# A change to a kernel

A Trainium2 kernel in raw Bass. Each change is traced through the code before it is run; then its result is given, and at the end why.

## The inputs

From the reference program:

~~~python
D_MODEL = 1024
BATCH = 1
SEQ = 256
DEPTH = 1
EPS = 1e-6
NEG_INF = -1e30
DN_HEADS = 4
DN_DK = 128
DN_DV = 128
DN_KEY_W = DN_HEADS * DN_DK
DN_VAL_W = DN_HEADS * DN_DV
DN_CONV = 4
DN_CHUNK = 64
N_DIR = 2
DA_GROUPS = ((128, 1), (512, 4), (2048, 16))
DA_HEADS = 4
DA_HD = 128
DA_W = len(DA_GROUPS) * DA_HEADS * DA_HD
RP_BUCKETS = 32
RP_MAX_DIST = 1024
PEER_HEADS = 8
PEER_NKEYS = 128
PEER_QDIM = 256
PEER_TOPK = 16
PEER_EXPERTS = PEER_NKEYS * PEER_NKEYS
PEER_TOKEN_BLOCK = 128
IN_WIDTHS = (DN_KEY_W, DN_KEY_W, DN_VAL_W, DN_VAL_W, N_DIR * DN_HEADS, N_DIR * DN_HEADS,
             DA_W, DA_W, DA_W, D_MODEL, D_MODEL)
DEPTH_2 = 2
N_MIXERS = 2
N_NSA_LAYERS = (DEPTH_2 + 1) // 2
N_HGRN_LAYERS = DEPTH_2 // 2
NSA_HEADS = 16
NSA_KV_GROUPS = 4
NSA_GROUP_SIZE = NSA_HEADS // NSA_KV_GROUPS
NSA_HEAD_DIM = D_MODEL // NSA_HEADS
NSA_Q_DIM = NSA_HEADS * NSA_HEAD_DIM
NSA_KV_DIM = NSA_KV_GROUPS * NSA_HEAD_DIM
CMP_BLOCK = 32
CMP_STRIDE = 16
SEL_BLOCK = 64
def setup_inputs(seed=0):
    out = dict(first_inputs(seed))
    for name, value in second_inputs(seed + 1).items():
        if name != "x":
            out[name + "_2"] = value
    return out
def setup_inputs(seed=0):
    import zlib
    import numpy as np
    out = dict(_drawn_inputs(seed))
    spreads = {}
    factors = {'dn_out_norm': 3.255,
     'ada_b_2': 3.428,
     'norm_g_2': 6.272,
     'nsa_q_gain_2': 8.0,
     'nsa_k_gain_2': 8.0,
     'nsa_cmp_pe_2': 8.0,
     'hgrn_lower_bounds_2': 8.0,
     'hgrn_out_gain_2': 8.0}
    for name, (base, spread) in spreads.items():
        noise = np.random.default_rng([zlib.crc32(name.encode()), seed]).standard_normal(out[name].shape)
        drawn = base * np.exp(spread * noise) if base else spread * noise
        out[name] = jnp.asarray(drawn.astype(out[name].dtype))
    for name, factor in factors.items():
        out[name] = (out[name] * factor).astype(out[name].dtype)
    return out
~~~

## The kernel

This version passes the check below. Parts that the changes do not touch are left out, as marked.

~~~python
from contextlib import ExitStack
import numpy as np
import concourse.bass as bass
from concourse import mybir
from concourse.alu_op_type import AluOpType as ALU
F32 = mybir.dt.float32
BF16 = mybir.dt.bfloat16
U32 = mybir.dt.uint32
F32R = mybir.dt.float32r
ACT = mybir.ActivationFunctionType
AX = mybir.AxisListType
P = 128
T = 256
NT = T // P
D = 1024
KD = D // P
# ... lines 17 to 19 left out
SLOTS = 3
SLOTW = KD * 512
C_ID, C_FLIP, C_ONES, C_UP, C_LO = (i * P for i in range(5))
# ... lines 23 to 25 left out
C_EPS = C_LL + LEVELS * P
C_IOTA = C_EPS + 1
# ... lines 28 to 50 left out
    cst = np.zeros((P, C_ALL), np.float32)
# ... lines 52 to 58 left out
        pair = (p[:, None] // (2 * b) == p[None, :] // (2 * b))
# ... lines 60 to 68 left out
    for g, (side, step) in enumerate(DILATIONS):
# ... lines 70 to 78 left out
    def link(ins):
        count[0] += 1
        ins.then_inc(sem, 1)
        eng.wait_ge(sem, count[0])
# ... lines 83 to 97 left out
        self.plan = []
        self.issued = 0
        self.taken = 0
# ... lines 101 to 106 left out
    def load(self, sp, upto):
        for n in range(self.issued, min(upto, len(self.plan))):
            if n >= SLOTS:
                sp.wait_ge(self.used, n - SLOTS + 1)
            src, k, width = self.plan[n]
            sp.dma_start(self.view(n, k, width), src).then_inc(self.loaded[n % SLOTS], 16)
            self.issued = n + 1
    def take(self, pe):
        n = self.taken
        self.taken = n + 1
        pe.wait_ge(self.loaded[n % SLOTS], 16 * (n // SLOTS + 1))
        _, k, width = self.plan[n]
        return self.view(n, k, width)
    def free(self, pe, made, n):
        pe.wait_ge(made, n)
        pe.sem_inc(self.used, 1)
class Stage:
    number = 0
    def __init__(self, S, name):
        Stage.number += 1
        self.S, self.nc, self.name, self.ctx, self.sems = S, S.nc, f"{name}{Stage.number}", ExitStack(), []
    def sb(self, name, shape, dt=F32):
        return self.ctx.enter_context(self.nc.sbuf_tensor(f"{self.name}_{name}", shape, dt))
    def sem(self, name):
        s = self.nc.alloc_semaphore(f"{self.name}_{name}")
        self.sems.append(s)
        return s
    def __enter__(self):
        return self
    def __exit__(self, kind, value, trace):
        if kind is None:
            if self.sems:
                self.nc.clear_and_free_semaphores(self.sems)
                self.nc.all_engine_barrier()
            self.ctx.close()
# ... lines 142 to 159 left out
        turned, made, copied, filled, stored = (st.sem(n) for n in (
            "turned", "vectors_made", "copied", "ones_row", "vectors_stored"))
# ... lines 162 to 213 left out
class Conditioning:
    def __init__(self, S, st, which, banks, column_bank):
        self.S, self.which, self.banks, self.cb = S, which, banks, column_bank
        self.row = st.sb("ada_row", [P, 2, P])
        self.made, self.moved, self.turned, self.taken = (st.sem(n) for n in (
            "ada_row_made", "ada_row_moved", "ada_row_turned", "ada_columns_taken"))
        self.stored = [st.sem(f"ada_gate_stored{i}") for i in range(2)]
    @staticmethod
    def plan(S, n):
        for c in range(6):
            S.w.add(S.dram["ada_w_2"][n // 2, n % 2][:, c * 512:(c + 1) * 512], 512)
    def tensor(self, pe, first=0, end=None):
        S, nc = self.S, self.S.nc
        first_of_group = S.cst[:, C_ID:C_ID + P].rearrange("p (g s) -> p g s", g=4)[:, :, 0]
        def turn(i, c):
# ... lines 229 to 249 left out
    def scalar(self, act, first=0, end=None):
        S = self.S
        total = 6 * len(self.which)
        for i in range(first, total if end is None else end):
            n, c = self.which[i // 6], i % 6
            act.wait_ge(self.made, i + 1)
            if i >= 2 and (i - 2) % 6 < 4:
                act.wait_ge(self.turned, (i - 2) // 6 * 4 + (i - 2) % 6 + 1)
            elif i >= 2:
                act.wait_ge(self.stored[i % 2], 16 * ((i - 2) // 6 + 1))
            act.activation(self.row[:, i % 2, :], S.ps[:, self.banks[i % 2], 0:P], ACT.Copy).then_inc(self.moved, 1)
            if c >= 4:
                act.wait_ge(self.moved, i + 1)
                act.dma_start(S.gate_rows[n, (c - 4) * 512:(c - 3) * 512].rearrange("(g n) -> g n", g=4),
                              self.row[0:97:32, i % 2, :]).then_inc(self.stored[i % 2], 16)
            if c == 4:
                act.wait_ge(self.turned, 4 * (i // 6 + 1))
                act.activation(S.ada_cols[:, n, :], S.ps[:, self.cb, 0:16], ACT.Copy).then_inc(self.taken, 1)
        if end in (None, total):
            for q in self.stored:
                act.wait_ge(q, 16 * len(self.which))
def condition(S, n):
    with Stage(S, "ada") as st:
        work = Conditioning(S, st, (n,), (0, 1), 2)
        with S.nc.Block() as block:
            @block.sync
            def _(sp):
                S.w.load(sp, S.w.taken + 6 + SLOTS)
            @block.scalar
            def _(act):
                work.scalar(act)
# ... lines 281 to 287 stand in the diff
        sq = st.sb("square", [P, D])
        ss = st.sb("sumsq", [P, NT])
        rs = st.sb("rstd", [P, NT])
        gr = st.sb("gain_row", [P, D])
        mod = st.sb("shift_scale", [P, 2 * KD])
        gate_in = st.sem("gate_in")
        shift = None
        if ada is not None:
# ... lines 296 to 301 stand in the diff
                if token_gain is not None:
                    sp.dma_start(gr[:, :], token_gain.partition_broadcast(P)).then_inc(row_in, 16)
# ... lines 304 to 310 stand in the diff
                    if a:
                        act.wait_ge(summed, a)
# ... lines 313 to 318 stand in the diff
                if ada is not None:
                    link(nc.vector.tensor_tensor(mod[:, :], S.ada_cols[:, ada, :], S.col[:, COL_ADA + ada * 24:COL_ADA + ada * 24 + 2 * KD], ALU.add))
                    link(nc.vector.tensor_scalar(gain, gain, 1.0, None, ALU.add))
                    link(nc.vector.tensor_tensor(gain, gain, S.col[:, COL_NG + ada * KD:COL_NG + (ada + 1) * KD], ALU.mult))
                dve.wait_ge(summed, NT)
                nc.vector.tensor_scalar(ss[:, :], ss[:, :], 1.0 / D, EPS, ALU.mult, ALU.add).then_inc(meaned, 1)
# ... lines 325 to 328 left out
                if token_gain is not None:
                    dve.wait_ge(row_in, 16)
                    dve.wait_ge(scaled, NT)
                    for a in range(NT):
                        nc.vector.tensor_tensor(keep[:, a, :], xn[:, a, :], gr[:, :], ALU.mult).then_inc(moved, 1)
                if turn:
                    for a in range(NT):
                        for half in range(2):
# ... lines 337 to 341 left out
                            if shift is None:
                                nc.vector.tensor_tensor(dst, src, g, ALU.mult).then_inc(moved, 1)
                            else:
                                s = shift[:, 4 * half:4 * half + 4].rearrange("p (k o) -> p k o", o=1).to_broadcast(wide)
                                link(nc.vector.tensor_tensor(dst, src, g, ALU.mult))
                                nc.vector.tensor_tensor(dst, dst, s, ALU.add).then_inc(moved, 1)
                if ada is not None:
                    dve.wait_ge(row_in, 16)
                    dve.wait_ge(gate_in, 16)
# ... lines 351 to 356 stand in the diff
                        for k in range(KD):
                            last = nc.tensor.transpose(S.ps[:, 2 * a + k // 4, (k % 4) * P:(k % 4 + 1) * P],
                                                       xn[:, a, k * P:(k + 1) * P], S.cst[:, C_ID:C_ID + P])
                            if k % 4 == 3:
                                last.then_inc(turned, 1)
def project(S, lhs, units, on_act=(), on_dve=(), pads=()):
# ... lines 363 to 366 left out
    with Stage(S, "project") as st:
# ... lines 368 to 371 left out
        made, act_moved, dve_moved, chain, padded = (st.sem(n) for n in ("made", "act_moved", "dve_moved", "chain", "padded"))
# ... lines 373 to 384 left out
        with nc.Block() as block:
# ... lines 386 to 389 left out
            def _(pe):
# ... lines 391 to 393 left out
                def free():
                    nonlocal used
                    if used and with_parts:
                        pe.wait_ge(made, used)
                        if b == 1:
                            pe.sem_inc(S.w.used, 1)
                        pe.sem_inc(spent, 1)
                    elif used:
                        S.w.free(pe, made, used)
                    used = 0
# ... lines 404 to 413 left out
                for u in units:
# ... lines 415 to 418 left out
                    fresh = w is None
# ... lines 420 to 461 left out
            def _(dve):
# ... lines 463 to 465 left out
                def split_block(b):
# ... lines 467 to 469 left out
                    dve.wait_ge(S.w.loaded[n % SLOTS], 16 * (n // SLOTS + 1))
                    if b >= 3:
                        dve.wait_ge(spent, b - 1)
                    for h in range(2):
                        part = half(h, k * width)
                        high_part(nc, high[:, part], w[:, part]).then_inc(masked, 1)
                        dve.wait_ge(masked, 2 * b + h - 1)
                        low_part(nc.vector, low[:, part], w[:, part], high[:, part]).then_inc(split_made, 1)
# ... lines 478 to 494 left out
def copy_units(dests):
    def mover(dst, act):
        def move(eng, bank, link):
            n = dst.free_size()
            src = bank[:, 0:n]
            if len(dst.shape) == 3:
                src = src.rearrange("p (a b) -> p a b", a=dst.shape[1])
            return eng.activation(dst, src, ACT.Copy) if act else eng.tensor_copy(dst, src)
        return move
    on_act = {i: mover(d, True) for i, d in enumerate(dests) if i % 2 == 0}
    on_dve = {i: mover(d, False) for i, d in enumerate(dests) if i % 2 == 1}
    return on_act, on_dve
NH = 4
HD = 128
def plan_mix(S):
    w_in = S.dram["w_in"][0]
    for c in range(4):
# ... lines 512 to 517 stand in the diff
    S.w.add(S.dram["w_branch_da"][0], 1024)
    for c in range(4):
        S.w.add(w_in[:, 6672 + c * 512:6672 + (c + 1) * 512], 512)
    for c in range(2):
        S.w.add(S.dram["w_out"][0][:, c * 512:(c + 1) * 512], 512)
def deltanet_inputs(S, x, z, ab, q, k, v):
    nc = S.nc
    with Stage(S, "conv") as st:
        y = st.sb("convolved", [P, 12, T])
        sq = st.sb("squares", [P, 8, T])
        chain, convolved, activated, squared, summed, rooted, inverted = (st.sem(n) for n in (
            "chain", "convolved", "activated", "squared", "summed", "rooted", "inverted"))
        norm = S.ps[:, 0:4, :].rearrange("p b (h t) -> p (b h) t", h=2)
        work = Conditioning(S, st, (0,), (4, 5), 6)
        with nc.Block() as block:
# ... lines 533 to 536 left out
            def _(dve):
# ... lines 538 to 554 left out
                for half, dst in ((0, q), (1, k)):
                    dve.wait_ge(rooted, half + 1)
                    part = sq[:, 4 * half:4 * half + 4, :]
# ... lines 558 to 587 left out
def deltanet(S, ab, q, k, v, o):
# ... lines 589 to 592 left out
    with Stage(S, "delta") as st:
# ... lines 594 to 610 left out
        lt = st.sb("lmat", [P, 4, NH, P])
        tm = st.sb("inverse", [P, 4, NH, P])
# ... lines 613 to 618 stand in the diff
                 "sig", "state_rows", "pool_chain", "sigb", "gexp", "g_rows")
        s = {n: st.sem(n) for n in names}
# ... lines 621 to 628 left out
        with nc.Block() as block:
            @block.sync
# ... lines 631 to 637 stand in the diff
                act.wait_ge(s["chain"], 1)
                link(act.activation(scr[:, 0, :], tmp[:, :, :].rearrange("p a c -> p (a c)"), ACT.Abs))
                link(act.activation(scr[:, 0, :], scr[:, 0, :], ACT.Exp, scale=-1.0))
                link(act.activation(scr[:, 1, :], scr[:, 0, :], ACT.Ln, bias=S.cst[:, C_ONES:C_ONES + 1]))
                act.wait_ge(s["in_ab"], 32)
# ... lines 643 to 653 stand in the diff
                    act.wait_ge(s["rows_read"], n + 1)
                    act.activation(dec[:, n, :, :], dec[:, n, :, :], ACT.Exp).then_inc(s["gexp"], 1)
                for n in range(4 * LEVELS):
# ... lines 657 to 659 left out
                    act.activation(pr[:, n % 2, :, :], bank(n % 2), ACT.Copy).then_inc(s["prod_read"], 1)
            @block.vector
            def _(dve):
# ... lines 663 to 687 left out
                nc.vector.tensor_tensor(dg[:, :, :, :], last_g[:, :, :, :], gc[:, :, :, :], ALU.subtract).then_inc(s["g_rows"], 1)
# ... lines 689 to 691 left out
                for n in range(4):
                    dve.wait_ge(s["turned"], n + 1)
                    dst = (kt if n < 2 else vt)[:, n % 2, :, :]
                    nc.vector.tensor_copy(dst, bank(4 + n % 2)).then_inc(s["turned_read"], 1)
# ... lines 696 to 712 left out
                for level in range(LEVELS):
                    for n, (r, a) in enumerate(GROUPS):
# ... lines 715 to 717 left out
                        nc.vector.tensor_tensor(tm[:, n, :, :], tm[:, n, :, :], bank(b), ALU.subtract).then_inc(s["upd_read"], 1)
                        nc.vector.tensor_tensor(tt[:, n, :, :], tt[:, n, :, :], bank(b + 1), ALU.subtract).then_inc(s["upd_read"], 1)
# ... lines 720 to 739 left out
                for r, n in enumerate(SECOND):
                    dve.wait_ge(s["s_made"], r + 3)
                    nc.vector.tensor_tensor(dec[:, n, :, :], dec[:, n, :, :], bank(6 + r), ALU.subtract).then_inc(s["s_read"], 1)
                for a in range(NT):
                    dve.wait_ge(s["o_made"], a + 1)
                    nc.vector.tensor_copy(o[:, a, :, :], bank(a)).then_inc(s["turned_read"], 1)
# ... lines 746 to 754 left out
                        nc.gpsimd.tensor_tensor(mk[:, i % 2, :, :], lt[:, n, :, :], wide(S.cst[:, c:c + P]), ALU.mult).then_inc(s["masked"], 1)
            @block.tensor
# ... lines 757 to 762 stand in the diff
                    mm(S.ps[:, 6, r * 8:r * 8 + 8], tri, g[:, r, :, :].rearrange("p a h -> p (a h)")).then_inc(s["gcum_made"], 1)
                for n, (r, a) in enumerate(GROUPS):
# ... lines 765 to 770 stand in the diff
                    a = n % 2
                    for h in range(NH):
                        src = (k if n < 2 else v)[:, h, a * P:(a + 1) * P]
                        last = nc.tensor.transpose(bank(4 + n % 2)[:, h, :], src, S.cst[:, C_ID:C_ID + P])
# ... lines 775 to 800 left out
                def second(i):
# ... lines 802 to 850 left out
def head_norm_gate_turn(S, o, z, gain, nh, dst):
    nc = S.nc
    with Stage(S, "headnorm") as st:
# ... lines 854 to 856 left out
        gain_in, squared, summed, rooted, ready, turned, moved, chain = (st.sem(n) for n in (
# ... lines 858 to 905 left out
        scored, maxed, exped, turned, copied, valued, normed, chain, flipped, moved = (st.sem(n) for n in (
            "scored", "maxed", "exped", "turned", "copied", "valued", "normed", "chain", "flipped", "moved"))
# ... lines 908 to 924 left out
                def score(i):
                    a, h = unit[i]
                    if a == 0:
                        pe.wait_ge(hank_in[h], 3 * 16)
                    if i >= 2:
                        pe.wait_ge(exped, i - 1)
                    for g in range(3):
                        out = scores(i)[:, g * T:(g + 1) * T]
                        nc.tensor.matmul(out, aq[:, g * NH + h, a * P:(a + 1) * P], ak[:, g * NH + h, :], start=True, stop=False)
                        last = nc.tensor.matmul(out, S.cst[:, C_FLIP:C_FLIP + P],
                                                hank[:, g * NH + h, P - a * P:P - a * P + T], start=False, stop=True)
                    last.then_inc(scored, 1)
# ... lines 937 to 996 left out
def transpose_model(S, src, dst):
    nc = S.nc
    with Stage(S, "turn") as st:
        turned, moved = st.sem("turned"), st.sem("moved")
# ... lines 1001 to 1016 left out
def run_mix(S):
    nc, W = S.nc, S.w
    with ExitStack() as ctx:
        def sb(name, shape):
            return ctx.enter_context(nc.sbuf_tensor(name, shape, F32))
        norm_stage(S, S.col[:, COL_MIX:COL_MIX + KD])
        odT = sb("o_dn_t", [P, NH, T])
        with ExitStack() as inner:
            def sbi(name, shape):
                return inner.enter_context(nc.sbuf_tensor(name, shape, F32))
# ... lines 1027 to 1029 left out
            with nc.sbuf_tensor("conv_in", [P, 12, T + 3], F32) as x:
# ... lines 1031 to 1042 left out
            with nc.sbuf_tensor("o_dn", [P, NT, NH, HD], F32) as o:
# ... lines 1044 to 1046 left out
        with ExitStack() as inner:
            def sbi(name, shape):
                return inner.enter_context(nc.sbuf_tensor(name, shape, F32))
# ... lines 1050 to 1074 left out
        gates = sb("gates", [P, NT, 2 * D])
# ... lines 1076 to 1078 left out
        units, on_act = [], {}
# ... lines 1080 to 1097 left out
def out_projection(S, gate=None):
    units, on_dve = [], {}
    with ExitStack() as ctx:
        tmp = ctx.enter_context(S.nc.sbuf_tensor(f"gated{S.w.taken}", [P, 4, 512], F32)) if gate is not None else None
        for c in range(2):
            units += [("token", 0), ("token", 1), "next"]
            for a in range(NT):
                def add(eng, bank, link, a=a, c=c):
                    part = S.h[:, a, c * 512:(c + 1) * 512]
# ... lines 1107 to 1112 left out
PH = 8
TOPK = 16
NKEYS = 128
PICKS = PH * TOPK
LOT = 8
# ... lines 1118 to 1195 stand in the diff
                    for c in range(2):
                        last = nc.tensor.matmul(S.ps[:, 2 * a + c, :], diag[:, t % 4, :], v_rows(t)[:, c * BANK:(c + 1) * BANK],
                                                start=(i == 0), stop=(i == PICKS - 1))
# ... lines 1199 to 1219 stand in the diff
            def _(dve):
                link = linker(dve, chain)
                done = [0]
                def settle(n):
                    done[0] += n
                    dve.wait_ge(batch, done[0])
                def top16(rows, values, index, n):
                    for r in range(n):
                        nc.vector.max(values[:, r, 0:8], rows[:, r, :]).then_inc(batch, 1)
                    settle(n)
                    yield
                    for r in range(n):
                        nc.vector.max_index(index[:, r, 0:8], values[:, r, 0:8], rows[:, r, :]).then_inc(batch, 1)
                    settle(n)
                    yield
                    for r in range(n):
                        nc.vector.match_replace(rows[:, r, :], values[:, r, 0:8], rows[:, r, :], -3e38).then_inc(batch, 1)
                    settle(n)
                    yield
                    for r in range(n):
                        nc.vector.max(values[:, r, 8:16], rows[:, r, :]).then_inc(batch, 1)
                    settle(n)
                    yield
                    for r in range(n):
# ... lines 1244 to 1310 stand in the diff
                    nc.vector.tensor_tensor(S.h[:, a, :], S.h[:, a, :], S.ps[:, 2 * a:2 * a + 2, :].rearrange("p c n -> p (c n)"),
# ... lines 1312 to 1329 stand in the diff
O_KC, O_VC, O_KS, O_VS, O_KW, O_VW, O_GL = (D + i * KG * DH for i in range(7))
def plan_nsa(S):
    w = S.dram["nsa_w_in_2"][0]
# ... lines 1333 to 1337 left out
def nsa_prepare(S, x, qT, kT, kcT, VC, hank, hank_in):
    nc = S.nc
    NHQ = QH + 2 * KG
    with Stage(S, "nsa_prep") as st:
# ... lines 1342 to 1355 left out
        gain_in, rows_in, w_in, zeroed, gained, squared, summed, rooted, ready, turned, moved, chain, hidden, pe_read, acted, kc_made, kc_sq, kc_sum, kc_root, kc_ready, kc_turned, vc_made = (
            st.sem(n) for n in ("gains_in", "pe_rows_in", "compress_w_in", "zeroed", "gained", "squared", "summed", "rooted", "ready", "turned", "moved",
# ... lines 1358 to 1370 left out
        with nc.Block() as block:
# ... lines 1372 to 1407 left out
            def _(dve):
                link = linker(dve, chain)
                def move(i):
                    a, t = jobs[i]
                    dve.wait_ge(turned, i + 1)
                    dst, ix, c = turns[t]
                    d = dst[0:DH, ix[0]:ix[0] + 4, a * P:(a + 1) * P] if dst is qT else dst[0:DH, ix[0], :, a * P:(a + 1) * P]
                    nc.vector.tensor_copy(d, S.ps[0:DH, i % 6, :].rearrange("p (h t) -> p h t", h=4)).then_inc(moved, 1)
# ... lines 1416 to 1425 left out
                for (lo, c, n), gain in zip(parts, (0, 2, 3)):
                    for a in range(NT):
                        part = heads(c, n)[:, a]
# ... lines 1429 to 1495 left out
        gates = st.sb("gates", [P, NT, QH, 3])
# ... lines 1497 to 1511 left out
        units = [(a, h) for a in range(NT) for h in range(QH)]
        N = len(units)
        keys = lambda a: (a + 1) * P
# ... lines 1515 to 1620 left out
                def score(i):
                    a, h = units[i]
                    if i >= 3:
                        pe.wait_ge(exped, 2 * (i - 2))
                    for b in range(2):
                        out = S.ps[:, score_bank[i % 3], b * T:b * T + keys(a)]
                        nc.tensor.matmul(out, qT[:, h, a * P:(a + 1) * P], kT[:, b, h // QR, 0:keys(a)], start=True, stop=False)
                        last = nc.tensor.matmul(out, flip, hank[:, h, P - a * P:P - a * P + keys(a)], start=False, stop=True)
                    last.then_inc(scored, 1)
# ... lines 1630 to 1662 left out
    norm_stage(S, None, ada=0)
    with ExitStack() as ctx:
        def sb(name, shape):
            return ctx.enter_context(nc.sbuf_tensor(name, shape, F32))
        x = sb("nsa_x", [P, NT, O_GL + 3 * QH])
        qT = sb("nsa_q_t", [P, QH, T])
# ... lines 1669 to 1671 left out
        units, dests = [], []
# ... lines 1673 to 1683 left out
NG, NE, FF = 4, 16, 512
# ... lines 1685 to 1708 left out
    norm_stage(S, None, ada=2 * layer + 1)
# ... lines 1710 to 1724 left out
        both = st.sb("token_hot", [P, NT, NE])
# ... lines 1726 to 1752 left out
        place = places[:, 0:P].rearrange("p (o n) -> p o n", o=1)
        token = places[:, P:P + 2 * NT].rearrange("p (q o) -> p q o", o=1)
        router_in, scored, chain, shifted, exped, hot_made, counted, placed, indexed, experts_known = (st.sem(n) for n in (
            "router_in", "scored", "chain", "shifted", "exped", "hot_made", "counted", "placed", "indexed", "experts_known"))
# ... lines 1757 to 1773 left out
        iota = lambda n: S.cst[:, C_IOTA:C_IOTA + n].rearrange("p (o n) -> p o n", o=1).to_broadcast([P, NT, n])
# ... lines 1775 to 1781 left out
                def load(m, src):
                    _, k, width = S.w.plan[n0 + m]
                    sp.wait_ge(split_made, 2 * (m - SLOTS) + 2)
                    sp.dma_start(S.w.view(n0 + m, k, width), src).then_inc(S.w.loaded[(n0 + m) % SLOTS], 16)
# ... lines 1786 to 2070 left out
        S.w.taken = n0 + N
HH = 8
# ... lines 2073 to 2083 left out
        subbed, sigmoided, made, logged, turned, moved, summed, chain, lbed = (st.sem(n) for n in (
            "subtracted", "sigmoids", "decay_made", "logged", "turned", "moved", "summed", "chain", "bounds"))
        work = Conditioning(S, st, (3,), (4, 5), 6)
# ... lines 2087 to 2142 left out
        subbed, absed, exped, q_scaled, k_scaled, made, kept = (st.sem(n) for n in (
            "subtracted", "absolute", "decays", "q_scaled", "k_scaled", "made", "kept"))
# ... lines 2145 to 2213 left out
        subbed, exped, scaled, turned, moved, stated, state_moved, made, out_moved, chain = (st.sem(n) for n in (
            "subtracted", "exped", "scaled", "turned", "moved", "stated", "state_moved", "made", "out_moved", "chain"))
# ... lines 2216 to 2262 left out
def run_hgrn(S):
    nc = S.nc
    norm_stage(S, None, ada=2)
    with ExitStack() as ctx:
        def sb(name, shape=(P, HH, T)):
            return ctx.enter_context(nc.sbuf_tensor(f"hgrn_{name}", list(shape), F32))
        qT, f = sb("q_t"), sb("f_t")
        v, g = sb("v", (P, NT, D)), sb("g", (P, NT, D))
        units, on_act, on_dve = [], {}, {}
# ... lines 2272 to 2286 left out
        kT, cum, at = sb("k_t"), sb("cum"), sb("scores_t")
# ... lines 2288 to 2291 left out
        with nc.sbuf_tensor("hgrn_o", [P, NT, HH, P], F32) as o, nc.sbuf_tensor("hgrn_w", [P, 3, D], F32) as w:
# ... lines 2293 to 2298 left out
def program(nc, dram, out, segments=SEGMENTS):
    S = Shared()
    S.nc, S.dram = nc, dram
    with ExitStack() as ctx:
        S.h = ctx.enter_context(nc.sbuf_tensor("h", [P, NT, D], F32))
        S.hT = ctx.enter_context(nc.sbuf_tensor("h_t", [P, KD, T], F32))
        S.cst = ctx.enter_context(nc.sbuf_tensor("constants", [P, C_W], F32))
        S.col = ctx.enter_context(nc.sbuf_tensor("columns", [P, COL_W], F32))
        S.cond = ctx.enter_context(nc.sbuf_tensor("cond", [P, KD], F32))
        S.ada_cols = ctx.enter_context(nc.sbuf_tensor("ada_columns", [P, 4, 2 * KD], F32))
        S.gate_rows = nc.dram_tensor("gate_rows", (4, D), F32, kind="Internal").ap()
        S.ps = ctx.enter_context(nc.psum_tensor("psum", [P, 8, BANK], F32))
        S.vec = nc.dram_tensor("bias_of_relative_position", (28, BANK), F32, kind="Internal").ap()
        S.moe_x = [nc.dram_tensor(f"moe_tokens{i}", (T, D), F32, kind="Internal").ap() for i in range(2)]
        S.moe_y = [nc.dram_tensor(f"moe_results{i}", (NB * P, D), F32, kind="Internal").ap() for i in range(2)]
        S.w = WeightStream(nc, ctx)
        S.ring_view = lambda slot, k, width: S.w.view(slot, k, width)
        S.out_stored = ctx.enter_context(nc.semaphore("out_stored"))
        for plan, _ in segments:
            plan(S)
        setup(S)
        for n, (_, run) in enumerate(segments):
            with nc.sbuf_tensor(f"ada_gate{n}", [P, D if run not in (run_mix, run_peer) else 1], F32) as S.gate:
# ... lines 2322 to 2327 left out
def kernel(**inputs):
    import concourse.bacc as bacc
    from concourse.bass_utils import run_bass_kernel_spmd
    nc = bacc.Bacc("TRN2", target_bir_lowering=False, num_devices=1)
# ... lines 2332 to 2337 stand in the diff
    out = nc.dram_tensor("out", (1, T, D), F32, kind="ExternalOutput").ap()
    program(nc, dram, out)
    return run_bass_kernel_spmd(nc, [arrays], core_ids=[0]).results[0]["out"]
~~~

## The check

Each version is built for the chip and then run in the instruction-level simulator with its race detector on. The run must end, and the outputs must be finite and agree with the reference within bounds. A version can fail by a data race, a semaphore race, a deadlock, NaN or inf, wrong values, a read of memory that it has not written, or a refusal by the build. The simulator fills memory that was never written with NaN and refuses most reads of bytes that still belong to an earlier tile.

## Change 1, to the kernel above

~~~diff
--- before.py
+++ after.py
@@ -281,7 +281,7 @@
             @block.tensor
             def _(pe):
                 work.tensor(pe)
-def norm_stage(S, gain, ada=None, token_gain=None, keep=None, turn=True):
+def norm_stage(S, gain, ada=None, token_gain=None, keep=None, turn=True, extra=None):
     nc = S.nc
     with Stage(S, "norm") as st:
         xn = st.sb("normalised", [P, NT, D])
@@ -296,6 +296,7 @@
             shift, gain = mod[:, 0:KD], mod[:, KD:2 * KD]
         summed, meaned, rooted, scaled, turned, moved, row_in, chain = (st.sem(n) for n in (
             "summed", "meaned", "rooted", "scaled", "turned", "moved", "row_in", "chain"))
+        work = Conditioning(S, st, (extra,), (4, 5), 6) if extra is not None else None
         with nc.Block() as block:
             @block.sync
             def _(sp):
@@ -304,7 +305,7 @@
                 if ada is not None:
                     sp.dma_start(gr[:, :], S.dram["ada_b_2"][ada // 2, ada % 2:ada % 2 + 1, 2 * D:3 * D].partition_broadcast(P)).then_inc(row_in, 16)
                     sp.dma_start(S.gate[:, :], S.gate_rows[ada:ada + 1, :].partition_broadcast(P)).then_inc(gate_in, 16)
-                S.w.load(sp, S.w.taken + SLOTS)
+                S.w.load(sp, S.w.taken + (6 if work else 0) + SLOTS)
             @block.scalar
             def _(act):
                 for a in range(NT):
@@ -313,6 +314,8 @@
                     act.activation(sq[:, :], S.h[:, a, :], ACT.Square, accum_out=ss[:, a:a + 1]).then_inc(summed, 1)
                 act.wait_ge(meaned, 1)
                 act.activation(rs[:, :], ss[:, :], ACT.Sqrt).then_inc(rooted, 1)
+                if work:
+                    work.scalar(act)
             @block.vector
             def _(dve):
                 link = linker(dve, chain)
@@ -351,6 +354,8 @@
                     nc.vector.tensor_tensor(S.gate[:, :], S.gate[:, :], gr[:, :], ALU.add).then_inc(moved, 1)
             @block.tensor
             def _(pe):
+                if work:
+                    work.tensor(pe)
                 if turn:
                     for a in range(NT):
                         pe.wait_ge(scaled, a + 1)
@@ -512,6 +517,7 @@
         S.w.add(w_in[:, c * 512:(c + 1) * 512], 512)
     S.w.add(w_in[:, 2048:2064], 16)
     Conditioning.plan(S, 0)
+    Conditioning.plan(S, 1)
     for c in range(9):
         S.w.add(w_in[:, 2064 + c * 512:2064 + (c + 1) * 512], 512)
     S.w.add(S.dram["w_branch_dn"][0], 1024)
@@ -613,6 +619,7 @@
         tt = st.sb("inverse_t", [P, 4, NH, P])
         mk = st.sb("masked", [P, 2, NH, P])
         pr = st.sb("product", [P, 2, NH, P])
+        work = Conditioning(S, st, (1,), (4, 5), 7)
         names = ("in_ab", "chain", "act_chain", "g_ready", "gcum_made", "gcum_copied", "rows_made", "rows_read",
                  "grams_made", "grams_read", "turned", "turned_read", "masked", "prod_made", "prod_read", "upd_made",
                  "upd_read", "rhs_ready", "u_made", "u_read", "s_made", "s_read", "w_made", "w_read", "o_made", "softplus",
@@ -631,7 +638,7 @@
             def _(sp):
                 sp.dma_start(pdt[:, :], S.dram["dn_dt_bias"].rearrange("l r h -> l (r h)").partition_broadcast(P)).then_inc(s["in_ab"], 16)
                 sp.dma_start(pal[:, :], S.dram["dn_a_log"].rearrange("l r h -> l (r h)").partition_broadcast(P)).then_inc(s["in_ab"], 16)
-                S.w.load(sp, S.w.taken + SLOTS)
+                S.w.load(sp, S.w.taken + 6 + SLOTS)
             @block.scalar
             def _(act):
                 link = linker(act, s["act_chain"])
@@ -643,11 +650,13 @@
                 link(act.activation(pal[:, :], pal[:, :], ACT.Exp))
                 for a in range(NT):
                     act.activation(scr[:, 2, 8 * a:8 * a + 8], ab[:, a, 8:16], ACT.Exp, scale=-1.0).then_inc(s["sigb"], 1)
+                work.scalar(act, 0, 3)
                 act.wait_ge(s["gcum_copied"], 2)
                 link(act.activation(egc[:, :, :, :], gc[:, :, :, :], ACT.Exp))
                 for i, n in enumerate(SECOND):
                     act.wait_ge(s["rows_made"], n + 1)
                     act.activation(eg[:, i, :, :], bank(n), ACT.Exp).then_inc(s["state_rows"], 1)
+                work.scalar(act, 3)
                 act.wait_ge(s["g_rows"], 1)
                 link(act.activation(dg[:, :, :, :], dg[:, :, :, :], ACT.Exp))
                 for n in range(4):
@@ -757,6 +766,7 @@
             def _(pe):
                 def mm(out, lhsT, rhs, start=True, stop=True):
                     return nc.tensor.matmul(out, lhsT, rhs, start=start, stop=stop)
+                work.tensor(pe, 0, 3)
                 pe.wait_ge(s["g_ready"], 1)
                 for r in range(2):
                     tri = up if r == 0 else lo
@@ -765,6 +775,8 @@
                     for h in range(NH):
                         last = mm(bank(n)[:, h, :], g[:, r, a, h:h + 1].to_broadcast([P, P]), up if r == 0 else lo)
                     last.then_inc(s["rows_made"], 1)
+                work.tensor(pe, 3, 6)
+                pe.wait_ge(work.moved, 6)
                 for n in range(4):
                     if n >= 2:
                         pe.wait_ge(s["turned_read"], n - 1)
@@ -1118,78 +1130,88 @@
 def plan_peer(S):
     for c in range(4):
         S.w.add(S.dram["peer_wq"][0][:, c * 512:(c + 1) * 512], 512)
-    for n in range(1, 3):
-        Conditioning.plan(S, n)
-def peer_experts(S, qT, x2):
+    Conditioning.plan(S, 2)
+def peer_layer(S, x2):
     nc = S.nc
-    RA, HA = 2 * PH, PH
+    PARTS, HEADS = 4, PH // 4
+    RA = 2 * HEADS
+    LOT = HEADS * TOPK
     N = NT * PICKS
-    OWN, BUFS = 6, 9
-    PER = 3
-    EXP = PER * 15 + 4
-    with Stage(S, "experts") as st:
-        keys = st.sb("sub_keys", [P, 4 * PH, P])
-        sk, skT = keys[:, 0:2 * PH, :], keys[:, 2 * PH:4 * PH, :]
-        cand = keys[:, 0:2 * PH, :].rearrange("p (r b) n -> p r (b n)", b=2)
-        sc = st.sb("scores", [P, NT * RA, P])
-        sv = st.sb("top_values", [P, NT, RA, TOPK])
+    BUFS = 9
+    PHASES, SHIFT = 21, 12
+    chunks = [(a, c) for a in range(NT) for c in range(PARTS)]
+    with Stage(S, "peer") as st:
+        skT = st.sb("sub_keys_t", [P, 2 * PH, P])
+        qT = st.sb("q_t", [P, 2 * PH, T])
+        sc = st.sb("scores", [P, NT * 2 * PH, P])
+        sv = st.sb("top_values", [P, RA, TOPK])
         si = st.sb("top_index", [P, RA, TOPK], U32)
         sif = st.sb("top_index_f", [P, RA, TOPK])
-        cv = st.sb("cand_values", [P, NT, HA, TOPK])
-        ci = st.sb("cand_index", [P, HA, TOPK], U32)
-        part = st.sb("index_part", [P, 2, PICKS], U32)
-        partf = st.sb("index_part_f", [P, 2, PICKS])
-        pick = st.sb("picked", [P, 2, PICKS])
-        gs = st.sb("gate_sum", [P, HA])
+        cand = st.sb("candidates", [P, HEADS, TOPK * TOPK])
+        cv = st.sb("cand_values", [P, 2 * HEADS, TOPK])
+        ci = st.sb("cand_index", [P, HEADS, TOPK], U32)
+        part = st.sb("index_part", [P, 2, LOT], U32)
+        partf = st.sb("index_part_f", [P, 2, LOT])
+        pick = st.sb("picked", [P, 2, LOT])
+        gs = st.sb("gate_sum", [P, HEADS])
         experts = st.sb("index", [P, N], U32)
         gates = st.sb("gates", [P, N])
-        fresh = st.sb("uv_rows", [P, OWN, 2 * D])
+        rows_of = st.sb("uv_rows", [P, BUFS - 1, 2 * D])
+        old_x = S.hT[:, :, :].rearrange("p k t -> p (k t)")
         dots = st.sb("dots", [P, N])
         act_of = st.sb("gelu", [P, N])
         diag = st.sb("weight_diagonal", [P, 4, P])
-        old_q, old_x = qT.rearrange("p (b r) t -> p b (r t)", b=2), S.hT[:, :, :].rearrange("p k t -> p (k t)")
-        work = Conditioning(S, st, (1, 2), (4, 5), 6)
-        keys_in, turned, turned_read, scored, stored, chain, batch, shifted, exped, chosen = (st.sem(n) for n in (
-            "keys_in", "turned", "turned_read", "scored", "stored", "chain", "batch", "shifted", "exped", "chosen"))
+        keys_in, q_made, q_moved, scored, stored, chain, batch, shifted, exped, chosen = (st.sem(n) for n in (
+            "keys_in", "q_made", "q_moved", "scored", "stored", "chain", "batch", "shifted", "exped", "chosen"))
         rows_in = [st.sem(f"rows_in{j}") for j in range(BUFS)]
         dotted, geared, diag_made, summed, taken = (st.sem(n) for n in ("dotted", "gelu_made", "diagonal_made", "pick_summed", "sum_taken"))
         def buffer(t):
-            b = t % BUFS
-            return fresh[:, b, :] if b < OWN else old_q[:, b - OWN, :] if b < OWN + 2 else old_x
+            return rows_of[:, t % BUFS, :] if t % BUFS < BUFS - 1 else old_x
         u_rows = lambda t: buffer(t)[:, 0:D]
         v_rows = lambda t: buffer(t)[:, D:2 * D]
         with nc.Block() as block:
             @block.sync
             def _(sp):
-                sp.dma_start(sk[:, :, :], S.dram["peer_sub_keys"].rearrange("l h c k q -> k (l h c) q")).then_inc(keys_in, 16)
-                S.w.load(sp, S.w.taken + 12 + SLOTS)
+                sp.dma_start(skT[:, :, :], S.dram["peer_keys_t"]).then_inc(keys_in, 16)
+                S.w.load(sp, S.w.taken + PARTS + SLOTS)
             @block.gpsimd
             def _(pool):
                 for t in range(N):
-                    if t % PICKS == 0:
-                        pool.wait_ge(chosen, t // PICKS + 1)
+                    if t % LOT == 0:
+                        pool.wait_ge(chosen, t // LOT + 1)
                     if t >= BUFS:
                         pool.wait_ge(summed, t - BUFS + 1)
-                    elif t == OWN:
-                        pool.wait_ge(scored, 8)
+                    elif t == BUFS - 1:
+                        pool.wait_ge(q_made, 2 * PARTS)
                     nc.gpsimd.indirect_dma_start(buffer(t), None, S.dram["peer_uv"],
                                                  bass.IndirectOffsetOnAxis(ap=experts[:, t:t + 1], axis=0)).then_inc(rows_in[t % BUFS], 16)
             @block.tensor
             def _(pe):
-                pe.wait_ge(keys_in, 16)
-                for b in range(4):
-                    for j in range(4):
-                        last = nc.tensor.transpose(S.ps[:, b, j * P:(j + 1) * P], sk[:, 4 * b + j, :], S.cst[:, C_ID:C_ID + P])
-                    last.then_inc(turned, 1)
-                pe.wait_ge(turned_read, 4)
-                for b in range(8):
-                    for j in range(4):
-                        a, hc = divmod(4 * b + j, 2 * PH)
-                        last = nc.tensor.matmul(S.ps[:, b, j * P:(j + 1) * P], qT[:, hc, a * P:(a + 1) * P], skT[:, hc, :],
-                                                start=True, stop=True)
-                    last.then_inc(scored, 1)
-                pe.wait_ge(stored, 8)
-                work.tensor(pe)
+                def queries(c):
+                    w = S.w.take(pe)
+                    for b in range(2):
+                        if c:
+                            pe.wait_ge(q_moved, 2 * (c - 1) + b + 1)
+                        for j in range(2):
+                            for k in range(KD):
+                                last = nc.tensor.matmul(S.ps[:, 4 + b, j * T:(j + 1) * T], w[:, k, (2 * b + j) * P:(2 * b + j + 1) * P], S.hT[:, k, :],
+                                                        start=(k == 0), stop=(k == KD - 1))
+                        last.then_inc(q_made, 1)
+                def score(c):
+                    if c == 0:
+                        pe.wait_ge(keys_in, 16)
+                    pe.wait_ge(q_moved, 2 * c + 2)
+                    for a in range(NT):
+                        if c:
+                            pe.wait_ge(stored, 2 * (c - 1) + a + 1)
+                        for j in range(RA):
+                            last = nc.tensor.matmul(S.ps[:, 6 + a, j * P:(j + 1) * P], qT[:, RA * c + j, a * P:(a + 1) * P], skT[:, RA * c + j, :],
+                                                    start=True, stop=True)
+                        last.then_inc(scored, 1)
+                for c in range(PARTS):
+                    queries(c)
+                    score(c)
+                    S.w.free(pe, q_made, 2 * c + 2)
                 for t in range(N):
                     a, i = divmod(t, PICKS)
                     pe.wait_ge(diag_made, t + 1)
@@ -1199,21 +1221,28 @@
                     last.then_inc(summed, 1)
             @block.scalar
             def _(act):
-                def exponent(a):
-                    act.wait_ge(shifted, a + 1)
-                    act.activation(cv[:, a], cv[:, a], ACT.Exp).then_inc(exped, 1)
-                for b in range(4):
-                    act.wait_ge(turned, b + 1)
-                    act.activation(skT[:, 4 * b:4 * b + 4, :].rearrange("p r n -> p (r n)"), S.ps[:, b, :], ACT.Copy).then_inc(turned_read, 1)
-                for b in range(8):
-                    act.wait_ge(scored, b + 1)
-                    act.activation(sc[:, 4 * b:4 * b + 4, :].rearrange("p r n -> p (r n)"), S.ps[:, b, :], ACT.Copy).then_inc(stored, 1)
-                work.scalar(act, 0, 7)
+                def move(c):
+                    for b in range(2):
+                        act.wait_ge(q_made, 2 * c + b + 1)
+                        act.activation(qT[:, RA * c + 2 * b:RA * c + 2 * b + 2, :].rearrange("p r t -> p (r t)"), S.ps[:, 4 + b, :],
+                                       ACT.Copy).then_inc(q_moved, 1)
+                    for a in range(NT):
+                        act.wait_ge(scored, 2 * c + a + 1)
+                        act.activation(sc[:, a * 2 * PH + RA * c:a * 2 * PH + RA * (c + 1), :].rearrange("p r n -> p (r n)"), S.ps[:, 6 + a, :],
+                                       ACT.Copy).then_inc(stored, 1)
+                def exponent(m):
+                    act.wait_ge(shifted, m + 1)
+                    values = cv[:, HEADS * (m % 2):HEADS * (m % 2 + 1), :]
+                    act.activation(values, values, ACT.Exp).then_inc(exped, 1)
+                move(0)
                 exponent(0)
-                work.scalar(act, 7)
+                for c in range(1, PARTS):
+                    move(c)
+                exponent(1)
                 for t in range(N):
-                    if t == EXP:
-                        exponent(1)
+                    m, at = divmod(t, PHASES)
+                    if at == SHIFT + 1 and m + 2 < len(chunks):
+                        exponent(m + 2)
                     act.wait_ge(dotted, t + 1)
                     act.activation(act_of[:, t:t + 1], dots[:, t:t + 1], ACT.Gelu_apprx_tanh).then_inc(geared, 1)
             @block.vector
@@ -1244,67 +1273,69 @@
                         nc.vector.max_index(index[:, r, 8:16], values[:, r, 8:16], rows[:, r, :]).then_inc(batch, 1)
                     settle(n)
                     yield
-                def choose(a):
-                    dve.wait_ge(stored, 4 * a + 4)
-                    rows_of = sc[:, a * RA:(a + 1) * RA, :]
-                    yield from top16(rows_of, sv[:, a], si, RA)
-                    dve.wait_ge(turned, 4)
+                def choose(m):
+                    a, c = chunks[m]
+                    dve.wait_ge(stored, 2 * c + a + 1)
+                    scores = sc[:, a * 2 * PH + RA * c:a * 2 * PH + RA * (c + 1), :]
+                    best = cv[:, HEADS * (m % 2):HEADS * (m % 2 + 1), :]
+                    yield from top16(scores, sv, si, RA)
                     link(nc.vector.tensor_copy(sif[:, :, :], si[:, :, :]))
-                    pair = lambda x, c: x.rearrange("p (r c) k -> p c r k", c=2)[:, c]
-                    cube = [P, HA, TOPK, TOPK]
+                    pair = lambda x, c: x[:, :, :].rearrange("p (r c) k -> p c r k", c=2)[:, c]
+                    cube = [P, HEADS, TOPK, TOPK]
                     rows_i = lambda x: x.rearrange("p r (k o) -> p r k o", o=1).to_broadcast(cube)
                     rows_j = lambda x: x.rearrange("p r (o k) -> p r o k", o=1).to_broadcast(cube)
-                    link(nc.vector.tensor_tensor(cand.rearrange("p r (i j) -> p r i j", i=TOPK), rows_i(pair(sv[:, a], 0)),
-                                                 rows_j(pair(sv[:, a], 1)), ALU.add))
+                    link(nc.vector.tensor_tensor(cand[:, :, :].rearrange("p r (i j) -> p r i j", i=TOPK), rows_i(pair(sv, 0)),
+                                                 rows_j(pair(sv, 1)), ALU.add))
                     yield
-                    yield from top16(cand, cv[:, a], ci, HA)
-                    shift = pick[:, 0, :].rearrange("p (r k) -> p r k", r=HA)
-                    link(nc.vector.tensor_tensor(shift, cv[:, a], cv[:, a, :, 0:1].to_broadcast([P, HA, TOPK]), ALU.subtract))
-                    nc.vector.tensor_copy(cv[:, a], shift).then_inc(shifted, 1)
+                    yield from top16(cand, best, ci, HEADS)
+                    shift = pick[:, 0, :].rearrange("p (r k) -> p r k", r=HEADS)
+                    link(nc.vector.tensor_tensor(shift, best, best[:, :, 0:1].to_broadcast([P, HEADS, TOPK]), ALU.subtract))
+                    nc.vector.tensor_copy(best, shift).then_inc(shifted, 1)
                     cif = ci[:, :, :].rearrange("p r k -> p (r k)")
                     link(nc.vector.tensor_scalar(part[:, 0, :], cif, 4, None, ALU.logical_shift_right))
                     link(nc.vector.tensor_scalar(part[:, 1, :], cif, TOPK - 1, None, ALU.bitwise_and))
+                    yield
                     link(nc.vector.tensor_copy(partf[:, :, :], part[:, :, :]))
                     yield
-                    spots = rows_of.rearrange("p r n -> p (r n)")
+                    spots = scores.rearrange("p r n -> p (r n)")
                     e2 = spots.rearrange("p (n j) -> p n j", j=TOPK)
-                    e4 = spots.rearrange("p (r k j) -> p r k j", r=HA, k=TOPK)
+                    e4 = spots.rearrange("p (r k j) -> p r k j", r=HEADS, k=TOPK)
                     for c in range(2):
-                        place = partf[:, c, :].rearrange("p (n o) -> p n o", o=1).to_broadcast([P, PICKS, TOPK])
-                        iota = S.cst[:, C_IOTA:C_IOTA + TOPK].rearrange("p (o j) -> p o j", o=1).to_broadcast([P, PICKS, TOPK])
+                        place = partf[:, c, :].rearrange("p (n o) -> p n o", o=1).to_broadcast([P, LOT, TOPK])
+                        iota = S.cst[:, C_IOTA:C_IOTA + TOPK].rearrange("p (o j) -> p o j", o=1).to_broadcast([P, LOT, TOPK])
                         link(nc.vector.tensor_tensor(e2, place, iota, ALU.is_equal))
                         yield
                         link(nc.vector.tensor_tensor(e4, e4, rows_j(pair(sif, c)), ALU.mult))
                         yield
                         link(nc.vector.tensor_reduce(pick[:, c, :], e2, AX.X, ALU.add))
                         yield
-                    mine = slice(a * PICKS, (a + 1) * PICKS)
+                    mine = slice(m * LOT, (m + 1) * LOT)
                     link(nc.vector.scalar_tensor_tensor(pick[:, 0, :], pick[:, 0, :], float(NKEYS), pick[:, 1, :], ALU.mult, ALU.add))
                     link(nc.vector.tensor_copy(experts[:, mine], pick[:, 0, :]))
                     dve.sem_inc(chosen, 1)
-                    dve.wait_ge(exped, a + 1)
-                    link(nc.vector.tensor_reduce(gs[:, :], cv[:, a], AX.X, ALU.add))
+                    yield
+                    dve.wait_ge(exped, m + 1)
+                    link(nc.vector.tensor_reduce(gs[:, :], best, AX.X, ALU.add))
                     link(nc.vector.reciprocal(gs[:, :], gs[:, :]))
-                    link(nc.vector.tensor_tensor(gates[:, mine].rearrange("p (r k) -> p r k", r=HA), cv[:, a],
-                                                 gs[:, :].rearrange("p (r o) -> p r o", o=1).to_broadcast([P, HA, TOPK]), ALU.mult))
-                    yield
+                    link(nc.vector.tensor_tensor(gates[:, mine].rearrange("p (r k) -> p r k", r=HEADS), best,
+                                                 gs[:, :].rearrange("p (r o) -> p r o", o=1).to_broadcast([P, HEADS, TOPK]), ALU.mult))
                 def weigh(t):
                     dve.wait_ge(geared, t + 1)
                     if t >= 4:
                         dve.wait_ge(summed, t - 3)
                     nc.vector.tensor_scalar(diag[:, t % 4, :], S.cst[:, C_ID:C_ID + P], act_of[:, t:t + 1], gates[:, t:t + 1],
                                             ALU.mult, ALU.mult).then_inc(diag_made, 1)
-                for _ in choose(0):
-                    pass
-                second = choose(1)
+                for m in range(2):
+                    for _ in choose(m):
+                        pass
+                later = (step for m in range(2, len(chunks)) for step in choose(m))
                 for t in range(N):
                     dve.wait_ge(rows_in[t % BUFS], 16 * (t // BUFS + 1))
                     nc.vector.scalar_tensor_tensor(u_rows(t), u_rows(t), 1.0, x2[:, t // PICKS, :], ALU.mult, ALU.mult,
                                                    accum_out=dots[:, t:t + 1]).then_inc(dotted, 1)
                     if t:
                         weigh(t - 1)
-                    if t % PER == PER - 1:
-                        next(second, None)
+                    next(later, None)
                 weigh(N - 1)
                 for a in range(NT):
                     dve.wait_ge(summed, (a + 1) * PICKS)
@@ -1312,18 +1343,10 @@
                                             ALU.add).then_inc(taken, 1)
 def run_peer(S):
     nc = S.nc
-    with ExitStack() as ctx:
-        def sb(name, shape, dt=F32):
-            return ctx.enter_context(nc.sbuf_tensor(name, shape, dt))
-        x2 = sb("peer_x", [P, NT, D])
+    with nc.sbuf_tensor("peer_x", [P, NT, D], F32) as x2:
         norm_stage(S, S.col[:, COL_FFN:COL_FFN + KD], token_gain=S.dram["norm_ffn"], keep=x2)
-        with nc.sbuf_tensor("peer_q_t", [P, 2 * PH, T], F32) as qT:
-            units = []
-            for c in range(4):
-                units += [("feature", 0), ("feature", 2), "next"]
-            project(S, S.hT, units, *copy_units([qT[:, 2 * i:2 * i + 2, :] for i in range(8)]))
-            peer_experts(S, qT[:, :, :], x2)
-        norm_stage(S, None, token_gain=S.dram["norm_final"].rearrange("(l d) -> l d", l=1), keep=S.h, turn=False)
+        peer_layer(S, x2)
+    norm_stage(S, None, token_gain=S.dram["norm_final"].rearrange("(l d) -> l d", l=1), keep=S.h, turn=False, extra=2)
 QH, KG, QR, DH = 16, 4, 4, 64
 CB, CS, NC = 32, 16, 15
 CPAD = 32
@@ -2332,6 +2355,7 @@
     cst, onehot = shape_constants()
     arrays = {name: np.ascontiguousarray(a) for name, a in inputs.items()}
     arrays["cst"], arrays["onehot"] = cst, onehot
+    arrays["peer_keys_t"] = np.ascontiguousarray(arrays.pop("peer_sub_keys")[0].transpose(3, 0, 1, 2).reshape(P, 2 * PH, NKEYS))
     arrays["peer_uv"] = np.concatenate([arrays.pop("peer_u")[0], arrays.pop("peer_v")[0]], axis=1)
     dram = {name: nc.dram_tensor(name, a.shape, mybir.dt.from_np(a.dtype), kind="ExternalInput").ap()
             for name, a in arrays.items()}
~~~

### Trace

1. Diff, hunk by hunk.
- `norm_stage(..., extra=None)`: optional `Conditioning` on banks 4, 5 and column bank 6; load limit +6; calls on Activation and PE.
- `plan_mix`: six more ring entries after those of index 0.
- `deltanet`: `Conditioning(S, st, (1,), (4, 5), 7)`, load limit +6, `scalar(0,3)`/`scalar(3)`, `tensor(0,3)`/`tensor(3,6)`, then `pe.wait_ge(work.moved, 6)`.
- `plan_peer`: four query blocks, then index 2 only.
- `peer_layer`: query projection merged in; keys come transposed from the host; 8 chunks of 32 picks; nine row buffers, the last being `S.hT`.
- `run_peer`: the final norm gets `extra=2`, outside `x2`.
- `kernel`: `peer_keys_t` replaces `peer_sub_keys`.

2. Ring order. Mix plans 4 blocks, the 16-wide one, 6 for index 0, 6 for index 1, then nine. The conv stage takes index 0 and `deltanet` index 1. Peer plans 4+6; `queries(0..3)` take four and the final norm six. The total before the later segments is unchanged. In `peer_layer`, `load` runs to taken+7; its last n is taken+6, needing `used` ≥ taken+4, which the fourth `S.w.free(pe, q_made, 8)` supplies. `run_mix`'s call lines are partly left out; the order of stages follows the old plan.

3. `norm_stage` with `extra=2`: does anything share banks 4-6? `turn=False` removes the transposes, and no other PSUM use is printed. Activation runs `work.scalar` after `rooted`; DVE waits only on that stage's own sums and roots. No cycle. `ada_cols[:, 2]` and `gate_rows[2]` are read only in `norm_stage(ada=2)`, behind this stage's barrier. `Conditioning.scalar` copies all 128 partitions of banks 4 and 5, columns 0:128; the peer queries had filled those fully, so any stale values there would be finite.

4. `deltanet`, deadlock. PE starts with `tensor(0,3)`, needing Activation's `moved`. Activation reaches `scalar(0,3)` after waits on `chain` and `in_ab`, none printed on PE. Trip i=2 wants `turned` ≥ 1, made from row 0. The body of `tensor` (lines 229-249) is left out, so the exact lag of `turn` is unseen; any lag up to two trips serves. PE then does `gcum_made` (bank 6) and the four rows on `bank(n)`, n=0..3. Activation waits `gcum_copied` 2 and the rows, then runs `scalar(act, 3)`, while PE is in `tensor(3,6)`. Trip 5 needs bank 5 free, `moved` ≥ 4, from Activation's trip 3. Trip 4 wants `turned` 4, from PE. Activation's `g_rows` wait comes afterwards, and DVE signals `g_rows` before its first printed `turned` wait. No printed cycle.

5. `deltanet`, banks. Transposes go to `bank(4 + n % 2)`. Can they overwrite conditioning rows? `pe.wait_ge(work.moved, 6)` holds them until Activation's sixth copy. Column bank 7 is read by the `taken` copy of trip 4, which nobody waits on. It precedes the sixth `moved` copy on Activation's queue, and the Trainium skill's PSUM page calls that queue strict FIFO. So the same wait covers a later write to `bank(7)`. Bank 6 is kept for `gcum`, which explains 7 rather than 6.

6. Peer, PE and Activation. `queries(c)`: `w[:, k, (2b+j)*P...]` is [128,128], `S.hT[:, k, :]` is [128,256], output half a bank. Two groups in one bank run one after the other, so `start` of j=1 clears only the bits of a finished group. c=1, b=1 waits `q_moved` ≥ 2, c=3, b=1 waits 6: exactly the copies of the previous chunk. `score(c)` waits `q_moved` 2c+2 and, for banks 6+a, `stored` 2(c-1)+a+1. Activation's `move(c)` increments in that order. `exponent(0)` sits between `move(0)` and `move(1)`; it needs `shifted` 1, which DVE gives after `stored` 1. `choose(1)` then needs `stored` 3, after `exped` 1. No cycle.

7. Keys. `transpose(3, 0, 1, 2).reshape(P, 16, 128)` gives [q, (h c), k], matching `skT[:, RA*c+j, :]` as right operand. PE waits `keys_in` 16 before the first read.

8. `old_x` on `S.hT`: first gathered into at t=8, after `pool.wait_ge(q_made, 8)`, meaning the last query matmul finished. Later uses (t=17) wait `summed` t-8. Each `rows_in[j]` has one gather in flight.

9. Does `PHASES = 21` agree with the generator? `top16` yields 5. `choose` yields 5, 1 (cand), 5, 1 (part), 1 (partf), 6 (two places), 1 (chosen): 20. The tail has no yield, so it runs in the same `next` as the beginning of the following chunk. The period is therefore 20, not 21. With k=m-2: `shifted` is issued at DVE trip 20k+11, `chosen` at 20k+19, the tail's `exped` wait at 20k+20.

10. Does the mismatch deadlock? Activation runs `exponent(k+2)` at trip 21k+13, having needed `dotted` for trips up to 21k+12. DVE at its tail has issued `dotted` through 20k+20. The need is 21k+12 ≤ 20k+20, so k ≤ 8; k ends at 5 (117 against 120). In the other direction, `shifted` comes at 20k+11, and `weigh` there needs `geared` 20k+11, while Activation has already done 21k+13. For k=0: 12 and 20; for k=3: 75 and 80; for k=5 as above. Trips 13, 34, 55, 76, 97, 118 give exponents 2 to 7, once each. The mismatch closes with slack.

11. Are `experts` and `gates` ready? Chunk 2's `chosen` comes at trip 19, needed at pick 64; chunk 7's at 119, needed at 224. `gates` for chunk 7 are written at trip 120. `N = 256` exhausts the generator. Pool's prefetch is bounded by `chosen` per 32.

12. Shared scratch. `sv`, `si`, `sif`, `cand`, `part`, `pick` are used only by DVE and each read is chained by `link` or `settle` before the next chunk. `cv` halves alternate; half m%2 is rewritten in chunk m+2, after chunk m's tail. Activation touches a half only between `shifted` and `exped`. Shapes: `scores` is 512 wide, so `e2` is [P,32,16] and `e4` is [P,2,16,16]; `pair(sv, 0)` is [P,2,16]. The loop variable `c` shadows the chunk's `c`, but `scores` was formed earlier. Removing `turned` 4 is safe, since `cand` no longer aliases the keys.

13. Main PE loop uses banks 0-3, and queries and scores 4-7, so there is no overlap. The last DVE add waits `summed` 128 and 256.

14. Space. New peer tensors: 106496 for keys, queries, scores and rows, plus 10120 small, 116616 bytes. The old ones with `qT` and the row come to 114208. Growth is about 2.4 KiB; `deltanet` grows 1 KiB. The full total needs `C_W` and `COL_W`, whose lines are left out.

15. Weighing: no fault was found. The riskiest access is `exponent` against the 20-step generator, closed by 117 ≤ 120. Next is bank 7, closed by `pe.wait_ge(work.moved, 6)` and FIFO order. What remains is unseen space and the unseen `tensor` body. The forecast is a pass.

Verdict before the run: it passes the check (chance of passing: 82 in 100).

### Result

The version passed the check. It also gave the right result on a Trainium2 chip.

## Why change 1 passed

A near version failed with a data race:

~~~text
PsumBankConflict: PSUM bank conflict (core 0): PE WRITE(psum) and the earlier Activation READ(psum) both use PSUM bank 4, partitions 0-31, and nothing orders them: the earlier instruction is Activation instruction #53 and engine PE is only synchronized with Activation instructions through #52.
Prior Instruction I-1120 : ACT Activation wait:S[delta5_ada_row_turned]>=3 out=[dt.float32@delta5_ada_row_set:[[256, 128], [1, 128]]] in=[dt.float32@psum_set+2048:[[4096, 128], [1, 128]], 0, 1, 0] func=ActivationFunctionType.Copy  update:S[delta5_ada_row_moved]++1
[cut]
~~~

From that version to this one:

~~~diff
--- before.py
+++ after.py
@@ -777,4 +777,5 @@
                     last.then_inc(s["rows_made"], 1)
                 work.tensor(pe, 3, 6)
+                pe.wait_ge(work.moved, 6)
                 for n in range(4):
                     if n >= 2:
~~~

The closest place is `deltanet`. The added `Conditioning(S, st, (1,), (4, 5), 7)` puts the six conditioning rows in PSUM banks 4 and 5, and PE then writes transposes to `bank(4 + n % 2)`, starting with bank 4. Activation copies each row out in `work.scalar`. The row for trip 4 lies in bank 4 and its copy waits `turned` ≥ 3, as the message's `wait:S[delta5_ada_row_turned]>=3` shows.

Without `pe.wait_ge(work.moved, 6)`, the near version's PE was ordered only through Activation #52, while #53 was that bank-4 read. The writer is not named; it is likely the first transpose, `n = 0`. With the wait, all six copies are complete before any transpose. The column-bank read for `taken` stands ahead of the sixth copy on the same queue.

The rule comes from the skill's PSUM page and the message: two engines may not access one bank and quadrant unordered. The page says the hardware raises an error rather than arbitrating; no chip run of the near version is shown. In the kernel before the change, `deltanet` held no `Conditioning`, so this pair did not exist.

The 21-step exponent schedule against the 20-step generator also holds: for the last chunk, 21·5+12 = 117 ≤ 120.

The trace in hindsight. Step 5 decided it: it names the transposes on banks 4 and 5 and the wait that holds them, which is the line the near version lacks.

Step 3 is false in "DVE waits only on that stage's own sums and roots": with `token_gain` set, it also waits `row_in` 16, from the sync DMA issued ahead of `load`, and `scaled`. No cycle follows.

Step 12 is loose in "each read is chained by `link` or `settle`": `nc.vector.tensor_copy(best, shift)` reads `pick` and itself increments only `shifted`. The `link` on the next instruction, the `tensor_scalar` into `part`, covers the copy before it on the same queue, so that read is ordered before `pick` is written again and the conclusion stands.

The yields (20), the trips 13 to 118 and the byte sums recount correctly.

Step 4 rested on the left-out body of `tensor`, steps 2 and 14 on other left-out lines. The pass settles the space and the ring order for the simulator, and the chip run gave the right result.

To carry over. When a helper that fills PSUM banks on PE and empties them on Activation is placed before other PE work on those banks, check that PE waits for the last copy out, not only for the copies the helper itself waited on.
